# A change to a kernel

A Trainium2 kernel in Tile. Each change is traced through the code before it is run; then its result is given, and at the end why.

## The inputs

From the reference program:

~~~python
D_MODEL = 1024
BATCH = 1
SEQ = 256
DEPTH = 2
F32 = jnp.float32
GRID_W = 64
CTX_LEN = 256
EPS = 1e-6
LRU_WIDTH = D_MODEL // 2
LRU_BLOCKS = 8
LRU_BLOCK = LRU_WIDTH // LRU_BLOCKS
LRU_C = 8.0
CONV_W = 4
CONV_PAD = (2, 1)
GLA_HEADS = 4
GLA_DK = 64
GLA_DV = 128
GLA_KEY = GLA_HEADS * GLA_DK
GLA_VAL = GLA_HEADS * GLA_DV
GLA_RANK = 16
GLA_TAU = 16.0
GLA_CHUNK = 64
MIX_WIDTH = LRU_WIDTH + GLA_VAL
EVEN_SPLITS = (LRU_WIDTH, LRU_WIDTH, GLA_KEY, GLA_KEY, GLA_VAL, GLA_VAL, GLA_RANK, GLA_RANK)
EVEN_IN = sum(EVEN_SPLITS)
ATT_HEADS = 8
KV_HEADS = 2
Q_PER_KV = ATT_HEADS // KV_HEADS
HEAD_DIM = 128
ROPE_THETA = 10000.0
Q_BLOCK = 128
QKV_SPLITS = (ATT_HEADS * HEAD_DIM, KV_HEADS * HEAD_DIM, KV_HEADS * HEAD_DIM)
QKV_WIDTH = sum(QKV_SPLITS)
N_GROUPS = 4
EXPERTS_PER_GROUP = 4
N_EXPERTS = N_GROUPS * EXPERTS_PER_GROUP
EXPERT_HIDDEN = 512
TOP_K = 2
kernel_name = "hybrid_rglru_gla_gqa_hmoe_dit"
~~~

The reference program's inputs, by name, type and shape:

~~~text
x: float32 [1, 256, 1024]
c: float32 [1, 1024]
ctx: float32 [1, 256, 1024]
c_ctx: float32 [1024]
norm1: float32 [2, 1024]
norm2: float32 [2, 1024]
w_ada: float32 [2, 1024, 6144]
b_ada: float32 [2, 6144]
ev_w_in: float32 [1, 1024, 2592]
ev_conv_w: float32 [1, 4, 512]
ev_conv_b: float32 [1, 512]
ev_lru_wa: float32 [1, 2, 8, 64, 64]
ev_lru_ba: float32 [1, 2, 512]
ev_lru_wi: float32 [1, 2, 8, 64, 64]
ev_lru_bi: float32 [1, 2, 512]
ev_lru_lam: float32 [1, 2, 512]
ev_gla_wg: float32 [1, 2, 16, 256]
ev_gla_bg: float32 [1, 2, 256]
ev_gla_norm: float32 [1, 128]
ev_w_out: float32 [1, 1024, 1024]
od_w_qkv: float32 [1, 1024, 1536]
od_q_norm: float32 [1, 128]
od_k_norm: float32 [1, 128]
od_w_o: float32 [1, 1024, 1024]
moe_wg: float32 [2, 1024, 4]
moe_bg: float32 [2, 4]
moe_we: float32 [2, 1024, 16]
moe_be: float32 [2, 16]
moe_w1: float32 [2, 16, 1024, 512]
moe_w3: float32 [2, 16, 1024, 512]
moe_w2: float32 [2, 16, 512, 1024]
~~~

## The kernel

This version passes the check below. Parts that the changes do not touch are left out, as marked.

~~~python
from contextlib import ExitStack
import numpy as np
import concourse.bass as bass
import concourse.tile as tile
from concourse import mybir
from concourse._compat import with_exitstack
from concourse.masks import make_identity
F32 = mybir.dt.float32
F32R = mybir.dt.float32r
BF16 = mybir.dt.bfloat16
I32 = mybir.dt.int32
AF = mybir.ActivationFunctionType
# ... lines 13 to 16 left out
P = 128
# ... lines 18 to 20 left out
EPS = 1e-6
NE = 16
NU = 12
BIG = 8
SEQ = (0, 8, 1, 2, 9, 3, 4, 10, 5, 6, 7, 11)
# ... lines 26 to 92 left out
ZY = 1
# ... lines 94 to 113 left out
        self.tc, self.engine, self.on = tc, engine, False
# ... lines 115 to 123 left out
def backbone(ctx, tc, I, out):
# ... lines 125 to 128 left out
        for e, nm in ((act, "a"), (dve, "d"), (pool, "g"), (pe, "p"), (sp, "s")):
            e.on = nm in names
    const = ctx.enter_context(tc.tile_pool(name="const", bufs=1))
    rt = ctx.enter_context(tc.tile_pool(name="rt", bufs=1))
    raw_p = ctx.enter_context(tc.tile_pool(name="raw", bufs=N_RAW))
    split_p = ctx.enter_context(tc.tile_pool(name="split", bufs=N_SPLIT))
    acc_p = ctx.enter_context(tc.tile_pool(name="acc", bufs=N_ACC, space=PSUM))
    aux_p = ctx.enter_context(tc.tile_pool(name="aux", bufs=3, space=PSUM))
    ada_p = ctx.enter_context(tc.tile_pool(name="ada", bufs=1, space=PSUM))
    dram = ctx.enter_context(tc.tile_pool(name="dram", bufs=1, space=DRAM))
    def acc():
        return acc_p.tile([P, 512], F32, tag="acc", name="acc")
# ... lines 141 to 143 left out
    slots = [(split_p, ("hi", "lo"))] * N_ADA + [(raw_p, "raw")] * N_RAW
# ... lines 145 to 181 left out
                r = Pair(*(pl.tile([P, 1024], F32R, tag=t, name="raw").bitcast(F32) for t in tag))
# ... lines 183 to 190 left out
                r = pl.tile([P, 2048], F32, tag=tag, name="raw")
# ... lines 192 to 277 left out
        where.update((key, n) for n, (key, _) in enumerate(order))
# ... lines 279 to 301 left out
    ident = const.tile([P, P], F32, name="ident")
# ... lines 303 to 313 left out
    act.activation(ce, cv, AF.Exp, scale=-1.0)
# ... lines 315 to 323 left out
    def rsqrt(dst, ssum, n, scale):
        v = const.tile([P, n], F32, tag="rs_v", name="rs_v", bufs=3)
        dve.tensor_scalar(v, ssum, scale, EPS, op0=ALU.mult, op1=ALU.add)
        rsqrt_of(dst, v, n)
    def rsqrt_of(dst, v, n):
        t = const.tile([P, n], F32, tag="rs_t", name="rs_t", bufs=3)
        pool.tensor_tensor(dst, v, half_neg[:, 0:n], op=ALU.pow)
        dve.tensor_tensor(t, dst, dst, op=ALU.mult)
        dve.scalar_tensor_tensor(t, t, -0.5, v, op0=ALU.mult, op1=ALU.mult)
        dve.scalar_tensor_tensor(dst, t, 1.5, dst, op0=ALU.add, op1=ALU.mult)
# ... lines 334 to 336 left out
            ada_ps["ps"] = ada_p.tile([P, 512], F32, tag="ada", name="ada")
        ps, b = ada_ps["ps"], 3 * l + j
# ... lines 339 to 351 left out
        for _ in range(min(n, len(ada_todo))):
# ... lines 353 to 362 left out
            ad0_ps[n] = ada_p.tile([P, 512], F32, tag="ada", name="ad0")
# ... lines 364 to 371 left out
        ps = []
# ... lines 373 to 386 left out
        ps = aux()
# ... lines 388 to 433 left out
    def split(src, on_act=True):
        hi = split_p.tile([P, 1024], F32R, tag="hi", name="whi")
        lo = split_p.tile([P, 1024], F32R, tag="lo", name="wlo")
# ... lines 437 to 454 left out
        pe.matmul(ps, a[0], b[0], start=first, stop=False)
        pe.matmul(ps, a[0], b[1], start=False, stop=False)
        pe.matmul(ps, a[1], b[0], start=False, stop=last)
# ... lines 458 to 466 left out
    def unit_cols(name, b, hT, done, tokens_still, tiles=range(4), halves=(0, 1), after=None, on_act=True,
# ... lines 468 to 470 left out
        if by_tile:
            parts = []
            for h in halves:
                raw = feed((name, b, h))
# ... lines 475 to 486 left out
        for n, h in enumerate(halves):
            raw = feed((name, b, h))
# ... lines 489 to 506 left out
    def norm_T(hp, wide):
        ss = hp.tile([P, 4], F32, name="ss1")
        rs = hp.tile([P, 4], F32, name="rs1")
# ... lines 510 to 516 left out
            jk = split_p.tile([P, D], F32R, tag="hi", name="jk")
# ... lines 518 to 527 left out
        ps, rows = aux(), tmp("rows")
# ... lines 529 to 558 left out
    def first_unit(hT, parts, done):
# ... lines 560 to 566 left out
            x, y = raws[n // 2][:, n % 2 * 1024:(n % 2 + 1) * 1024], split_p.tile([P, 1024], F32R, tag="hi", name="whi")
# ... lines 568 to 570 left out
            y = split_p.tile([P, 1024], F32R, tag="lo", name="wlo")
# ... lines 572 to 590 left out
        x, hi = weights_hi(0)
# ... lines 592 to 594 left out
        for n in range(3):
# ... lines 596 to 600 left out
            x, hi = weights_hi(n + 1)
# ... lines 602 to 670 left out
        for nm, m, c, b in (("A2", n2, 0, 3 * l + 2), ("B2", mod[l], 2, 3 * l + 1)):
# ... lines 672 to 679 left out
        ps = aux()
# ... lines 681 to 684 left out
        ps = aux()
# ... lines 686 to 696 left out
    def route(l, NT, tmp, stream, h2_of, router):
# ... lines 698 to 700 left out
        pl = ada_p.tile([P, 512], F32, tag="ada", name="pl") if l else acc()
# ... lines 702 to 776 left out
        def scale(t):
            rss[t] = rt.tile([P, 1], F32, tag=f"r2{t}", name="r2")
            rsqrt_of(rss[t], ssq[:, t0 + t, 1:2], 1)
        def tile_(t, late=False):
            i = stream(t)
            if l:
                for h in range(2):
                    sl = slice(h * 512, (h + 1) * 512)
                    x = xres[:, t0 + t, sl].rearrange("q (p k) -> q p k", k=4)
                    hi, lo = (v[:, t, sl].rearrange("q (k p) -> q p k", k=4) for v in h2_of(t))
# ... lines 787 to 814 left out
        R.tile, R.logits, R.scale, R.halves_0 = tile_, both, scale, halves_0
        R.finish = lambda early=None: route_end(R, l, NT, early)
        return R
    def route_end(R, l, NT, early=None):
# ... lines 819 to 857 left out
        def units(counts):
            cf, rank, cap = (rt.tile([P, NE], F32, tag=nm, name=nm) for nm in ("cf", "rank", "cap"))
            R.unit, R.half = (rt.tile([P, NE], F32, name=nm) for nm in ("unit", "half"))
            big = square_of(aux()[:, 0:NE * NE])
            dve.tensor_tensor(cf, counts, cfb, op=ALU.add)
            ci, cj = (cf.unsqueeze(d).to_broadcast([P, NE, NE]) for d in (2, 1))
            dve.tensor_tensor(big, cj, ci, op=ALU.is_gt)
            dve.tensor_reduce(rank, big, axis=AX.X, op=ALU.add)
            dve.tensor_scalar(cap, rank, float(BIG), None, op0=ALU.is_ge)
            dve.tensor_scalar(R.half, rank, float(BIG + 4), None, op0=ALU.is_ge)
            dve.tensor_scalar(cap, cap, -float(P // 2), float(P), op0=ALU.mult, op1=ALU.add)
            dve.scalar_tensor_tensor(R.unit, R.half, -4.0, rank, op0=ALU.mult, op1=ALU.add)
            R.rank = rank
            return cap
        def experts():
            big, of = square_of(aux()[:, 0:NE * NE]), rt.tile([P, NE], F32, tag="of", name="of")
# ... lines 874 to 914 left out
            small = split_p.tile([P, 1024], F32R, tag="hi", name="oh").bitcast(BF16)
# ... lines 916 to 962 left out
        def prepare(room=None):
# ... lines 964 to 970 left out
            if l == 0:
                at = R.Mf.rearrange("p t g e -> p t (g e)")
                dve.tensor_tensor(at, pos, cap.unsqueeze(1).to_broadcast([P, NT, NE]), op=ALU.subtract)
            for k in range(2):
# ... lines 975 to 977 left out
                row = rt.tile([P, NT], F32, tag=f"dst{k}", name=f"dst{k}")
                dve.tensor_scalar(row, tid[:, 0:NT], float(k * NTK), None, op0=ALU.add)
                w_ = row, wq[k].rearrange("p t o -> p (t o)"), tid[:, 0:NT]
                for n, x in zip((1, 2, 0), w_):
                    dve.tensor_tensor(v[:, :, n, :], M[k], x.unsqueeze(2).to_broadcast([P, NT, NE]), op=ALU.mult)
                R.vals.append(v)
        def tables(base, nm):
            ps, ne = aux(), R.vals[0].shape[3]
            for n in range(2 * NT):
                t, k = n // 2, n % 2
                oh = rt.tile([P, P], F32, tag="oh", name="oh", bufs=N_OH)
                dve.tensor_scalar(oh, iota, float(base), R.pk[k][:, t, :], op0=ALU.add, op1=ALU.is_equal)
                pe.matmul(ps[:, 0:3 * ne], oh, R.vals[k][:, t].rearrange("p a e -> p (a e)"),
                          start=(n == 0), stop=(n == 2 * NT - 1))
            w = rt.tile([P, ne], F32, tag=nm + "w", name=nm + "w")
            ix = rt.tile([P, 2 * ne], I32, tag=nm + "i", name=nm + "i")
            far = rt.tile([P, 2 * ne], F32, tag=nm + "f", name=nm + "f")
# ... lines 995 to 1002 left out
    def gather(l, dst, idx):
        n = h2d[l].shape[0]
        pool.indirect_dma_start(out=dst, out_offset=None, in_=h2d[l],
# ... lines 1006 to 1011 left out
    def spare(l, wk, d4, e, jx, jw, nb=2, c2=None):
# ... lines 1013 to 1021 left out
        for hf in range(2):
            ps = aux()
            for kk in range(4):
                k = 4 * hf + kk
                pe.transpose(ps[:, kk * P:(kk + 1) * P], xg[:, k * P:(k + 1) * P], ident)
            if c2 is None:
                act.activation(xT[:, hf * 512:(hf + 1) * 512], ps, AF.Copy)
# ... lines 1029 to 1034 left out
        for m in range(4):
            ps = aux()
            for n, w in enumerate((I["w1"], I["w3"])):
# ... lines 1038 to 1049 left out
            sl = wk.tile([P, 512], F32, tag="sl", name="slv", bufs=nb)
            act.activation(sl[:, 0:P], ps[:, 0:P], AF.Silu)
            dve.tensor_tensor(he[:, m, :], sl[:, 0:P], ps[:, P:2 * P], op=ALU.mult)
        ps = aux()
        for k in range(4):
            pe.transpose(ps[:, k * P:(k + 1) * P], he[:, k, :], ident)
        hT = wk.tile([P, 512], F32, tag="sl", name="hTv", bufs=nb)
        act.activation(hT, ps, AF.Copy)
        y = d4("yv")
        for m in range(4):
            wt = d4("wv")
            src = I["w2"][l, bass.ds(e, 1)].rearrange("o (k p) n -> (o p) k n", p=P)
# ... lines 1062 to 1066 left out
            act.activation(y[:, m * 256:(m + 1) * 256], ps[:, 0:256], AF.Copy, scale=cw)
        scatter(l, ci[:, 1:2], y)
    pa = ExitStack()
    hp = pa.enter_context(tc.tile_pool(name="hp", bufs=1))
    tp = pa.enter_context(tc.tile_pool(name="tp", bufs=N_TMP0))
    wp = pa.enter_context(tc.tile_pool(name="wp", bufs=N_WIDE))
    raw2_p = ctx.enter_context(tc.tile_pool(name="raw2", bufs=N_RAW2, side="right", reuse_waits="tile"))
    def tmp(name="t"):
        return tp.tile([P, 512], F32, tag="t", name=name)
    def wide(name="w"):
        if name in IN_B.split():
            return raw2_p.tile([P, 2048], F32, tag="raw", name=name).rearrange("p (m n) -> p m n", m=4)
        return wp.tile([P, 4, 512], F32, tag="w", name=name)
    pcol = hp.tile([P, 4, 12], F32, name="pcol")
    sp.dma_start(pcol, I["pcol"])
    for t in range(4):
        src = I["ctx"] if t < 2 else I["x"]
        sp.dma_start(xres[:, t, :], src[(t % 2) * P:(t % 2 + 1) * P, :])
    hb = hp.tile([P, 4, 4], F32, name="hb")
    dve.tensor_scalar(hb, pcol[:, :, 5:9], 0.5, None, op0=ALU.mult)
# ... lines 1087 to 1089 left out
    act.activation(e_, e_, AF.Exp, scale=-1.0)
# ... lines 1091 to 1104 left out
    slots += [(raw2_p, "raw")] * N_RAW2
# ... lines 1106 to 1108 left out
    def take_xa(m, ps):
        act.activation(xa[:, m, :], ps, AF.Copy)
# ... lines 1111 to 1117 left out
    def lru(d):
        th, a, b, q = (wide(n + str(d)) for n in ("th", "a", "b", "q"))
        for m in range(4):
            blk = slice(m * P, (m + 1) * P)
# ... lines 1122 to 1124 left out
            act.activation(th[:, m, :], pr, AF.Tanh, scale=0.5, bias=hb[:, m, d:d + 1])
            act.activation(b[:, m, :], pi, AF.Tanh, scale=0.5, bias=hb[:, m, 2 + d:3 + d])
            act.activation(a[:, m, :], th[:, m, :], AF.Exp, scale=nsp4[:, m, d:d + 1], bias=nsp4[:, m, d:d + 1])
            act.activation(th[:, m, :], th[:, m, :], AF.Tanh, scale=sp4[:, m, d:d + 1], bias=sp4[:, m, d:d + 1])
# ... lines 1129 to 1131 left out
        act.activation(q, q, AF.Sqrt, scale=0.25)
        for m in range(4):
# ... lines 1134 to 1137 left out
            else:
                for s, init in ((0, 0.0), (256, h[:, 0:1])):
                    sl = slice(s, s + 256)
# ... lines 1141 to 1148 left out
    sp.dma_start(gbc, I["gbc"])
    gnb = hp.tile([P, P], F32, name="gnb")
    sp.dma_start(gnb, I["gnb"])
    msk = hp.tile([P, 2, P], I32, name="msk")
    sp.dma_start(msk, I["gmask"])
    wlr = hp.tile([P, KD, 32], F32, name="wlr")
    sp.dma_start(wlr, I["w_lr"])
    wg4 = tmp("wg4")
    sp.dma_start(wg4, I["wg4"])
    lru(0)
    z_todo = list(range(8))
    def zeros(at):
# ... lines 1161 to 1165 left out
        for _ in range(n):
            i = z_todo.pop(0)
            (act, pool)[Z_Q].dma_start(yd[0][i * P:(i + 1) * P, :].rearrange("p (c n) -> p c n", n=512),
                                       zero.unsqueeze(1).to_broadcast([P, 2, 512]))
    zeros(0)
    qk = wide("qk")
    def take_qk(m, ps):
        with tc.high_priority():
            act.activation(qk[:, m, :], ps, AF.Copy)
    pin("qk")
# ... lines 1176 to 1185 left out
    act.activation(lrp, plr, AF.Copy)
    az, mz = wide("az"), wide("mz")
    for n in range(4):
# ... lines 1189 to 1191 left out
        bias = gbc[:, d, ct:ct + 1]
        act.activation(az[:, n, :], pz, AF.Abs, bias=bias)
        dve.tensor_scalar(mz[:, n, :], pz, bias, 0.0, op0=ALU.add, op1=ALU.min)
    act.activation(az, az, AF.Exp, scale=-1.0)
    act.activation(az, az, AF.Ln, bias=1.0)
# ... lines 1197 to 1201 left out
    for n in range(4):
        r = slice(None) if n < 2 else slice(None, None, -1)
        dve.tensor_tensor(mz[:, n, :], mz[:, n, :], az[:, n, :], op=ALU.subtract)
# ... lines 1205 to 1208 left out
    for d in range(2):
        dd = slice(2 * d, 2 * d + 2)
        g4 = g[:, dd, :].rearrange("p n (c i) -> p (n c) i", i=CH)
        last = g4[:, :, CH - 1:CH] if d == 0 else g4[:, :, 0:1]
        dve.tensor_tensor(kd[:, dd, :].rearrange("p n (c i) -> p (n c) i", i=CH), g4,
                          last.to_broadcast([P, 16, CH]), op=ALU.subtract)
        act.activation(kd[:, dd, :], kd[:, dd, :], AF.Exp, scale=-1.0 / 16)
        act.activation(dec[:, dd, :], last.rearrange("p (n c) o -> p n (c o)", n=2), AF.Exp, scale=1.0 / 16)
        dve.tensor_tensor(kd[:, dd, :], kd[:, dd, :], qk[:, 2:4, :], op=ALU.mult)
        act.activation(kg[:, dd, :], g[:, dd, :], AF.Exp, scale=-1.0 / 16)
        pool.tensor_tensor(kg[:, dd, :], kg[:, dd, :], qk[:, 2:4, :], op=ALU.mult)
        act.activation(qg[:, dd, :], g[:, dd, :], AF.Exp, scale=1.0 / 16)
        dve.scalar_tensor_tensor(qg[:, dd, :], qg[:, dd, :], 0.125, qk[:, 0:2, :], op0=ALU.mult, op1=ALU.mult)
    zeros(1)
    vt = wide("v")
    def take_v(m, ps):
        with tc.high_priority():
            act.activation(vt[:, m, :], ps, AF.Copy)
# ... lines 1227 to 1230 left out
    for n in range(4):
        ps = aux()
        for t in range(4):
            pe.transpose(ps[:, t * P:(t + 1) * P], kd[:, n, t * P:(t + 1) * P], ident)
        act.activation(kdT[:, n, :], ps, AF.Copy)
    S = {}
    for d in range(2):
        seq = list(range(8)) if d == 0 else [3, 2, 1, 0, 7, 6, 5, 4]
        for ct in range(2):
            n4 = 2 * d + ct
            dsb = [aux(), aux()]
            for c in seq[:-1]:
                pr, t = c % 2, c // 2
                row = slice(pr * CH, (pr + 1) * CH)
# ... lines 1245 to 1262 left out
    def take_r(m, ps):
        th = sg[:, m, :]
        act.activation(th, ps, AF.Tanh, scale=0.5)
        dve.scalar_tensor_tensor(th, th, 1.0, ps, op0=ALU.add, op1=ALU.mult)
        th3 = th.rearrange("p (h e) -> p h e", h=4)
        dve.scalar_tensor_tensor(th3, th3, 0.5, gnb.unsqueeze(1).to_broadcast([P, 4, P]),
# ... lines 1269 to 1275 left out
    half = [slice(pr * CH, (pr + 1) * CH) for pr in range(2)]
    for tpr in range(2):
        at = {}
        for d in range(2):
            ps = [aux(), aux()]
            for ti in range(2):
                tok = slice((2 * tpr + ti) * P, (2 * tpr + ti + 1) * P)
# ... lines 1283 to 1293 left out
            for pr in range(2):
# ... lines 1295 to 1297 left out
                if not G_HALF:
                    dve.copy_predicated(av, msk[:, d:d + 1, :].to_broadcast([P, 4, P]), pv)
                else:
                    for cp, hc in enumerate(half):
                        dve.copy_predicated(av[hc, :, hc], msk[hc, d:d + 1, hc].to_broadcast([CH, 4, CH]),
# ... lines 1303 to 1305 left out
        ps = [aux(), aux()]
        for ti in range(2):
            t = 2 * tpr + ti
            for ct in range(2):
                reg = slice((2 * ti + ct) * P, (2 * ti + ct + 1) * P)
# ... lines 1311 to 1323 left out
        for pr in range(2):
            o, jk = ob[:, 2 * tpr + pr, :], tmp("jk")
            act.activation(o, ps[pr], AF.Copy)
            for ti in range(2):
                for ct in range(2):
                    reg = slice((2 * ti + ct) * P, (2 * ti + ct + 1) * P)
                    n = (2 * tpr + ti) * 4 + 2 * ct + pr
                    act.activation(jk[:, 0:P], o[:, reg], AF.Square, accum_out=oss[:, n:n + 1])
    rsqrt(ors, oss, 16, 1.0 / P)
# ... lines 1333 to 1335 left out
    for t in range(4):
        for h in range(4):
            n = 4 * t + h
            ct, pr = h // 2, h % 2
            reg = slice((2 * (t % 2) + ct) * P, (2 * (t % 2) + ct + 1) * P)
            hs_ = slice(h * P, (h + 1) * P)
            dve.scalar_tensor_tensor(yb[:, t, hs_], ob[:, 2 * (t // 2) + pr, reg], ors[:, n:n + 1],
                                     sg[:, t, hs_], op0=ALU.mult, op1=ALU.mult)
# ... lines 1344 to 1347 left out
    def take_ga(m, ps):
        x2, x3 = tmp("ga2"), tmp("ga3")
        act.activation(x2, ps, AF.Square)
        dve.tensor_scalar(x2, x2, 0.044715, 1.0, op0=ALU.mult, op1=ALU.add)
        dve.tensor_tensor(x3, x2, ps, op=ALU.mult)
        act.activation(x3, x3, AF.Tanh, scale=GELU_C)
        dve.scalar_tensor_tensor(x3, x3, 1.0, ps, op0=ALU.add, op1=ALU.mult)
        dve.scalar_tensor_tensor(ya[:, m, :], x3, 0.5, ya[:, m, :], op0=ALU.mult, op1=ALU.mult)
    unit_cols("w_in", 4, hT, take_ga, False, after=ada_in)
    for b in range(4):
        ps = aux()
        for t in range(4):
            pe.transpose(ps[:, t * P:(t + 1) * P], yb[:, t, b * P:(b + 1) * P], ident)
        act.activation(mhi[:, 4 + b, :], ps, AF.Copy)
        dve.tensor_tensor(mlo[:, 4 + b, :], ps, mhi[:, 4 + b, :].bitcast(F32), op=ALU.subtract)
    for m in range(4):
        act.activation(mhi[:, m, :], ya[:, m, :], AF.Copy)
        dve.tensor_tensor(mlo[:, m, :], ya[:, m, :], mhi[:, m, :].bitcast(F32), op=ALU.subtract)
    pin("mix")
    load_router()
    for t in range(4):
        src = I["ctx"] if t < 2 else I["x"]
# ... lines 1370 to 1384 left out
    for n in range(2):
        def add_res(t, ps, n=n):
            y = tmp("y")
            sl = slice(n * 512, (n + 1) * 512)
# ... lines 1389 to 1391 left out
            if n == 1:
                if t == LATE_T:
                    late_h2[0](1)
                R.scale(t)
# ... lines 1396 to 1409 left out
    if N_SP0:
        more_slots(split_p, N_SP0, ("hi", "lo"))
# ... lines 1412 to 1416 left out
    xh_p = ctx.enter_context(tc.tile_pool(name="xh", bufs=2, reuse_waits="tile"))
    parts_p = pm.enter_context(tc.tile_pool(name="parts", bufs=N_PARTS, reuse_waits="tile"))
# ... lines 1419 to 1423 left out
    xg01 = parts_p.tile([P, 2048], F32, tag="raw", name="xg01")
    act.activation(xg01.rearrange("p (n s) -> p n s", s=P), iota.unsqueeze(1).to_broadcast([P, 16, P]), AF.Copy, scale=0.0)
    xs, hs = {}, {}
# ... lines 1427 to 1454 left out
    def prep_x(i):
        xg = xgs.pop(i)
        two = SEQ[i] >= BIG
        xh = xh_p.tile([P, KD, P], F32 if two else F32R, tag="xh", name="xf" if two else "xh")
        xl = None if two else xh_p.tile([P, KD, P], F32R, tag="xl", name="xl")
        for hf in range(2):
            ps = aux()
            for kk in range(4):
                k = 4 * hf + kk
                pe.transpose(ps[:, kk * P:(kk + 1) * P], xg[:, k * P:(k + 1) * P], ident)
            a = xh[:, 4 * hf:4 * hf + 4, :].rearrange("p k n -> p (k n)")
            act.activation(a, ps, AF.Copy)
            if not two:
                b = xl[:, 4 * hf:4 * hf + 4, :].rearrange("p k n -> p (k n)")
                dve.tensor_tensor(b, ps, a.bitcast(F32), op=ALU.subtract)
        xs[i] = xh, xl
    def halves(ps, lhsT, raws, sl, first, last):
        for o in range(2):
            c = slice(o * (P // 2), (o + 1) * (P // 2))
# ... lines 1474 to 1491 left out
    def hidden(i, n, h):
        if h == 0:
            hs[i, n] = acc()
        xh, xl = xs[i]
        if SEQ[i] >= BIG:
            raws = [feed((n, 0, i, o, h)) for o in range(2)]
            for kk in range(4):
                k = 4 * h + kk
                halves(hs[i, n], xh[:, k, :], raws, slice(kk * 512, (kk + 1) * 512), k == 0, k == KD - 1)
            return
        for q, wh, wl in quarters(i, n, h):
            for kk in range(2):
                k = 4 * h + 2 * q + kk
                mm3(hs[i, n], (xh[:, k, :], xl[:, k, :]), [x[:, kk * 512:(kk + 1) * 512] for x in (wh, wl)],
# ... lines 1506 to 1509 left out
    def last_tokens(i):
        u = slice(SEQ[i], SEQ[i] + 1)
# ... lines 1512 to 1520 left out
    def turn_last(i):
        ps = aux()
        for t in range(4):
            pe.transpose(ps[:, t * P:(t + 1) * P], last_ow[:, (i - NU + N_LAST) * 512 + t * P:][:, 0:P], ident)
        act.activation(back[i - NU], ps, AF.Copy)
# ... lines 1526 to 1550 left out
    if CAP:
        state["cap"] = where["w_qkv", 2, 0] + CAP - 1 - KA0
    def get_parts():
        state["cap"] = len(order)
        for t in F_ORDER:
            if t < N_PARTS:
                pt = parts_p.tile([P, 2048], F32, tag="raw", name="pt")
                parts[t] = fetch_moe(0, {"ya": pt[:, 0:D], "yb": pt[:, D:2 * D]}.get, t, 4)
            else:
                parts[t] = fetch_moe(0, d4, t, 4)
    def merge(t):
        ya, yb = parts[t]
        dve.tensor_tensor(ya, ya, yb, op=ALU.add)
        for n in range(2):
            sl = slice(n * 512, (n + 1) * 512)
# ... lines 1566 to 1569 left out
    state["lo"] = dve
    for e in range(NU):
        two = SEQ[e] >= BIG
# ... lines 1573 to 1577 left out
        sl = wk.tile([P, 512], F32, tag="sl", name="sl")
        act.activation(sl, hs[e, 0], AF.Silu)
# ... lines 1580 to 1582 left out
        with high_if(HE):
            dve.tensor_tensor(he.rearrange("q k p -> q p k"), sl.rearrange("q (p k) -> q p k", k=4),
                              hs[e, 1].rearrange("q (p k) -> q p k", k=4), op=ALU.mult)
        if e + 1 < NU:
            hidden(e + 1, 0, 0)
        ps = aux()
        for k in range(4):
            pe.transpose(ps[:, k * P:(k + 1) * P], he[:, k, :], ident)
        hh = wk.tile([P, 512], F32 if two else F32R, tag="hh", name="hf" if two else "hh")
        if not two:
            hl = wk.tile([P, 512], F32R, tag="hl", name="hl")
        with high_if(HE):
            act.activation(hh, ps, AF.Copy)
            if not two:
                dve.tensor_tensor(hl, ps, hh.bitcast(F32), op=ALU.subtract)
# ... lines 1598 to 1602 left out
        py = [acc(), acc()]
        for h in range(2):
            if two:
                raws = [feed((2, 0, e, o, h)) for o in range(2)]
                for n in range(2):
                    for kk in range(2):
                        k = 2 * h + kk
                        halves(py[n], hh[:, k * P:(k + 1) * P], raws,
                               slice(kk * D + n * 512, kk * D + (n + 1) * 512), k == 0, k == 3)
            else:
                for q, wh, wl in quarters(e, 2, h):
                    k = 2 * h + q
                    ks = slice(k * P, (k + 1) * P)
                    for n in range(2):
                        ws = slice(n * 512, (n + 1) * 512)
# ... lines 1618 to 1632 left out
        if e >= NU - N_LAST:
            yh, yl = last_y[e] = [wk.tile([P, D], F32R, tag="d4", name="yl", bufs=N_D4) for _ in range(2)]
            for n in range(2):
                sl = slice(n * 512, (n + 1) * 512)
                act.activation(yh[:, sl], py[n], AF.Copy, scale=wgt[:, SEQ[e]:SEQ[e] + 1])
                dve.scalar_tensor_tensor(yl[:, sl], py[n], wgt[:, SEQ[e]:SEQ[e] + 1], yh[:, sl].bitcast(F32),
                                         op0=ALU.mult, op1=ALU.subtract)
        else:
            y = d4("y")
            for n in range(2):
                act.activation(y[:, n * 512:(n + 1) * 512], py[n], AF.Copy, scale=wgt[:, SEQ[e]:SEQ[e] + 1])
            scatter(0, ix[:, NU + SEQ[e]:NU + SEQ[e] + 1], y)
    def finish_moe(t):
        for n in range(2):
            sl = slice(n * 512, (n + 1) * 512)
# ... lines 1648 to 1655 left out
            square(t, n, wk.tile([P, 512], F32, tag=("sl", "he")[n], name="jk"))
    A1, B1 = A1B1
    hs1 = [{}, {}]
    def norm1(s, tiles, xn_of, v_of):
        xn = {}
        for t in tiles:
            rs = rt.tile([P, 1], F32, tag=f"r1{t}", name="r1")
            rsqrt_of(rs, ssq[:, t, 1:2], 1)
            xn[t] = xn_of(t)
            if s in XN_ACT:
                act.activation(xn[t], xres[:, t, :], AF.Copy, scale=rs)
            elif s in XN_POOL:
                pool.tensor_scalar(xn[t], xres[:, t, :], rs, None, op0=ALU.mult)
            else:
                dve.tensor_scalar(xn[t], xres[:, t, :], rs, None, op0=ALU.mult)
        for k2 in range(0, KD, 2):
            ps = aux()
            for k in (k2, k2 + 1):
                for n, t in enumerate(tiles):
                    c = 256 * (k - k2) + n * P
                    pe.transpose(ps[:, c:c + P], xn[t][:, k * P:(k + 1) * P], ident)
            for k in (k2, k2 + 1):
                v = v_of()
                if s in N1_ACT:
                    act.activation(v, ps[:, 256 * (k - k2):256 * (k - k2) + 256], AF.Identity,
                                   scale=A1[:, k, s:s + 1], bias=B1[:, k, s:s + 1])
# ... lines 1682 to 1684 left out
                for n, t in enumerate(tiles):
                    hi, lo = (x[t][:, k, :] for x in hs1)
                    act.activation(hi, v[:, n * P:(n + 1) * P], AF.Copy)
                    (pool if (s, k % 2) in LO_POOL else dve).tensor_tensor(
                        lo, v[:, n * P:(n + 1) * P], hi.bitcast(F32), op=ALU.subtract)
    hi_ = ExitStack()
    if FIN_HIGH:
        hi_.enter_context(tc.high_priority())
    pin("fin")
    finish_moe(0)
    finish_moe(1)
    ada_go(KA0)
    if GATE:
        state["one"] = wk.tile([P, 512], F32, tag=("sl", "he")[GATE - 1], name="one")[:, 0:1]
        act.activation(state["one"], ones, AF.Copy)
    for t in range(2):
        for n in range(2):
            hs1[n][t] = xh_p.tile([P, KD, P], F32R, tag=("xh", "xl")[n], name="h1")
    norm1(1, (0, 1), lambda t: parts[t][0], lambda: wk.tile([P, 256], F32, tag="v", name="v", bufs=N_V))
    if FIN_HIGH == 1:
        hi_.close()
    finish_moe(2)
    finish_moe(3)
    hi_.close()
    ada_go(KA)
    pm.close()
    pb = ExitStack()
# ... lines 1712 to 1721 stand in the diff
        for t in (2, 3):
            hs1[n][t] = h[:, :, (t - 2) * P:(t - 1) * P]
    raw4_p = ctx.enter_context(tc.tile_pool(name="raw4", bufs=N_RAW4, side="right", reuse_waits="tile"))
    pin("n10")
    norm1(0, (2, 3), lambda t: xp.tile([P, D], F32, tag="xn", name="xn"),
          lambda: xp.tile([P, 256], F32, tag="v", name="v"))
    class Tokens:
        def __init__(self, tiles):
            self.tiles = tiles
        def __getitem__(self, key):
            _, k, t = key
            return self.tiles[t.start // P][:, k, :]
    hT = [Tokens(x) for x in hs1]
    px.close()
    tp1 = pb.enter_context(tc.tile_pool(name="tp1", bufs=N_TMP1, reuse_waits="tile"))
    p2 = ExitStack()
# ... lines 1738 to 1769 stand in the diff
        return [pl.tile(shape, F32R, name=name + x) for x in "hl"]
    def put(dst, src, at=lambda x: x):
        hi = at(dst[0])
        act.activation(hi, src, AF.Copy)
        if len(dst) == 2:
            dve.tensor_tensor(at(dst[1]), src, hi.bitcast(F32), op=ALU.subtract)
    def mm(ps, a, b, first=True, last=True):
        if len(a) == 2:
            mm3(ps, a, b, first, last)
        else:
            pe.matmul(ps, a[0], b[0], start=first, stop=last)
    kT = parts_of(hp2, [P, 2, 512], "kT", S3)
# ... lines 1782 to 1793 stand in the diff
            more_slots(xh_p, 2, ("xh", "xl"))
        if R4_AT == n:
            more_slots(raw4_p, N_RAW4)
    slots_at(0)
    state["high"] = HIGH_KV
    state["lo"] = (dve, pool)[KV_POOL]
    pin("kv")
    los[:] = LO_KV
    unit_cols("w_qkv", 2, hT, take_kv, True, by_tile=True)
    state["high"] = True
    state["lo"] = dve
# ... lines 1805 to 1813 stand in the diff
                    pe.transpose(pt[:, h * P:(h + 1) * P], z[:, h * P:(h + 1) * P], ident)
                qT[b, t] = parts_of(hp2, [P, 512], f"qT{b}{t}", S3)
                put(qT[b, t], pt)
            pending.append(turn)
        return f
    pin("q")
# ... lines 1820 to 1825 stand in the diff
    ada_go(Q1)
    flush()
    los[:] = LO_W
    pin("att")
# ... lines 1830 to 1836 stand in the diff
        mm(ps, [x[:, (h % 4) * P:(h % 4 + 1) * P] for x in qT[h // 4, t]], [x[:, h // 4, :] for x in kT])
# ... lines 1838 to 1846 stand in the diff
        g, p = h // 4, prob.pop((h, t))
        pt = aux()
        for k in range(4):
            pe.transpose(pt[:, k * P:(k + 1) * P], p[:, k * P:(k + 1) * P], ident)
        if t == 2:
            pT[h] = [[tp1.tile([P, 512], F32R, tag="t", name="pT") if V3 else tmp1("pT") for _ in range(1 + V3)]
                     for _ in range(2)]
        for k in range(2):
            put(pT[h][k], pt[:, k * 256:(k + 1) * 256].rearrange("p (k n) -> p k n", k=2),
                lambda x: x.rearrange("p (k n) -> p k n", k=2)[:, :, (t - 2) * P:(t - 1) * P])
        if t == 3:
            def out_():
                po = acc()
                q = pT.pop(h)
                for k in range(4):
                    mm(po[:, 0:256], [x[:, k, g * P:(g + 1) * P] for x in vv],
                       [x[:, (k % 2) * 256:(k % 2 + 1) * 256] for x in q[k // 2]], k == 0, k == 3)
                act.activation(ohi[:, h, :], po[:, 0:256], AF.Copy)
                dve.tensor_tensor(olo[:, h, :], po[:, 0:256], ohi[:, h, :].bitcast(F32), op=ALU.subtract)
            pending.append(out_)
    items = [(h, t) for h in range(8) for t in (2, 3)]
    for n in range(ATT_LAG):
        scores(*items[n])
    for n, it in enumerate(items):
        if n + ATT_LAG < len(items):
            scores(*items[n + ATT_LAG])
        flush()
# ... lines 1874 to 1876 left out
        if left > 8 >= len(ada_todo) or n == 0 and left <= 8:
            g1 = rows(tmp1, 0, 4, mod[1], 0)
        if left and not ada_todo:
            n2 = scale2(tmp1, 1)
# ... lines 1881 to 1886 left out
    h2s = [h2_p.tile([P, 2, D], F32R, name="h2" + n) for n in ("hi", "lo")]
# ... lines 1888 to 1892 left out
    tmp3 = tmp1
    pin("wo")
    for n in range(2):
        if n == 0:
            R = route(1, 2, tmp3, lambda t: 0, lambda t: h2s, router)
        def add_res1(t, ps, n=n):
# ... lines 1899 to 1903 left out
            if n == 1:
                R.scale(t)
# ... lines 1906 to 1917 left out
    def one_hots(q):
        oh, es = h2_p.tile([P, 2, 4, HC], F32R, tag="oh", name="oh", bufs=1), slice(4 * q, 4 * q + 4)
        for t in range(2):
            dve.scalar_tensor_tensor(oh[:, t], iota[:, 0:HC].unsqueeze(1).to_broadcast([P, 4, HC]), 1.0,
                                     pm_[:, t, es].unsqueeze(2).to_broadcast([P, 4, HC]), op0=ALU.add, op1=ALU.is_equal)
# ... lines 1923 to 1930 left out
    more_slots(split_p, N_SPLIT, ("hi", "lo"))
# ... lines 1932 to 1937 left out
    for k in range(2):
        dst = wt if k == 0 else tw
        dve.tensor_tensor(dst, R.M[k], R.wq[k].to_broadcast([P, 2, NE]), op=ALU.mult)
# ... lines 1941 to 1946 left out
    def gather_quad(q, k2, bank):
# ... lines 1948 to 1952 left out
        oh, ps = OH[q], bank()
# ... lines 1954 to 1958 left out
        for n, k in enumerate((k2, k2 + 1)):
            v, (A2, B2) = ps[:, n * 256:(n + 1) * 256], (c2[m][:, k, :] for m in ("A2", "B2"))
            act.activation(x[k // 4][:, k % 4, :], v, AF.Identity, scale=A2, bias=B2)
        for o in range(2):
            xT[2 * q + o] = [x[k // 4][:, k % 4, o * P:(o + 1) * P] for k in range(KD)]
    def back_pair(p):
        ps, es = ada_p.tile([P, 512], F32, tag="ada", name="cT"), slice(2 * p, 2 * p + 2)
        ohs = [OH[p // 2][:, t, 2 * (p % 2):2 * (p % 2) + 2, :].bitcast(F32).rearrange("p e s -> p (e s)")
               for t in range(2)]
        for t in range(2):
            pe.transpose(ps[:, t * P:(t + 1) * P], ohs[t], ident)
# ... lines 1970 to 1972 left out
        act.activation(ct_, ps[:, 0:256], AF.Copy)
# ... lines 1974 to 1978 left out
        return ada_p.tile([P, 512], F32, tag="ada", name="gat")
# ... lines 1980 to 2017 left out
    def half_of(p, n, h, between=None):
# ... lines 2019 to 2021 left out
        for kk in range(4):
            k = 4 * h + kk
            both(hs2[p, n], p, xT[p][k], raws, slice(kk * 512, (kk + 1) * 512), k == 0, k == KD - 1)
# ... lines 2025 to 2030 left out
    for p in range(NE // 2):
# ... lines 2032 to 2039 left out
        sl, he = (wk.tile([P, 512], F32, tag="y", name=nm, bufs=4) for nm in ("sl", "he"))
# ... lines 2041 to 2048 left out
        def turn_he():
            ps = ada_p.tile([P, 512], F32, tag="ada", name="heT")
            for k in range(4):
                pe.transpose(ps[:, k * P:(k + 1) * P], he[:, k, :], ident)
            act.activation(sl, ps, AF.Copy)
# ... lines 2054 to 2059 left out
        py = [aux(), aux()]
        for h in range(2):
            raws = [feed((2, 1, 2 * p + o, h)) for o in range(2)]
            for i in range(4):
                n, kk = (i % 2, i // 2) if p >= NE // 2 - KKM else (i // 2, i % 2)
                k = 2 * h + kk
                both(py[n], p, sl[:, k * P:(k + 1) * P], raws,
                     slice(kk * D + n * 512, kk * D + (n + 1) * 512), k == 0, k == 3)
            more(4 + 2 * h)
        ys = []
        for n in range(2):
            yh, yl = (wk.tile([P, 512], F32R, tag="y", name=nm, bufs=4) for nm in ("yh", "yl"))
            dve.scalar_tensor_tensor(py[n], py[n], ws, g2[n], op0=ALU.mult, op1=ALU.mult)
            act.activation(yh, py[n], AF.Copy)
            dve.tensor_tensor(yl, py[n], yh.bitcast(F32), op=ALU.subtract)
# ... lines 2075 to 2084 left out
    for n in range(2):
        for t in range(2):
            sl = slice(n * 512, (n + 1) * 512)
            x = xres[:, 2 + t, sl]
            dve.tensor_tensor(x, x, total[t][n], op=ALU.add)
            (sp, act)[t].dma_start(out[0, t * P:(t + 1) * P, sl], x)
    pm.close()
_OUT_SHAPE = (1, 256, 1024)
def _layout(i):
    f = {}
    f["x"] = i["x"].reshape(256, D)
    f["ctx"] = i["ctx"].reshape(256, D)
    f["cvec"] = np.stack([i["c"].reshape(P, KD), i["c_ctx"].reshape(P, KD)], axis=-1)
    f["w_ada"] = i["w_ada"]
    f["b1c"] = i["b_ada"][0, 0:2 * D].reshape(2, KD, P).transpose(2, 0, 1)
    f["n1c"] = i["norm1"].reshape(2, KD, P).transpose(2, 0, 1)
    n2 = np.zeros((2, P, 512), np.float32)
    ba = np.zeros((2, P, 512), np.float32)
    for c in range(4):
        for s in range(2):
            for l in range(2):
                if c < 2:
                    n2[l, 32 * c + 2 * (3 * l + 2) + s] = i["norm2"][l, c * 512:(c + 1) * 512]
                for j in range(3):
                    ba[l, 32 * c + 2 * (3 * l + j) + s] = i["b_ada"].reshape(2, 3, 4, 512)[l, j, c]
    f["n2rows"] = n2
    f["bada"] = ba
    def units(w, cols):
        w = w.reshape(KD, P, -1).transpose(1, 0, 2)
        return np.stack([w[:, :, c:c + 512].reshape(P, KD * 512) for c in cols])
    w = i["ev_w_in"][0]
# ... lines 2116 to 2129 stand in the diff
        pc[:, :, n] = r.reshape(4, P).T
    f["pcol"] = pc
    f["gbc"] = i["ev_gla_bg"][0].reshape(2, 2, P).transpose(2, 0, 1)
    wg = np.zeros((P, 2, 256), np.float32)
    for c in range(4):
        for d in range(2):
            wg[32 * c + 16 * d:32 * c + 16 * d + 16, d] = i["ev_gla_wg"][0, d]
    f["wg4"] = wg.reshape(P, 512)
    f["gnb"] = np.broadcast_to(i["ev_gla_norm"][0], (P, P))
    bd = np.zeros((2, 2, P, 4, P), np.float32)
    for g, nm in enumerate(("ev_lru_wa", "ev_lru_wi")):
        for n in range(8):
            r = 64 * (n % 2)
            bd[g, :, r:r + 64, n // 2, r:r + 64] = i[nm][0, :, n]
    f["bd"] = bd.reshape(2, 2, P, 512).transpose(2, 1, 0, 3).reshape(P, 4, 512)
    j, q = np.arange(P)[:, None], np.arange(P)[None, :]
    same = j // CH == q // CH
    f["gmask"] = np.stack([same & (j <= q), same & (j >= q)], axis=1).astype(np.int32)
    rw = np.zeros((2, P, KD, 20), np.float32)
    for nm, cs in (("moe_wg", slice(0, 4)), ("moe_we", slice(4, 20))):
        rw[0, :, :, cs] = i[nm][0].reshape(KD, P, -1).transpose(1, 0, 2)
        rw[1, :, :, cs] = i[nm][1].reshape(2, P, 4, -1).transpose(1, 0, 2, 3).reshape(P, KD, -1)
    f["rw"] = rw.transpose(1, 0, 2, 3)
    rb = np.concatenate([i["moe_bg"], i["moe_be"]], axis=1)
    f["rb"] = np.broadcast_to(rb[None], (P, 2, 20))
    q = np.arange(4)
    f["upm"] = np.broadcast_to((q[None, :] >= q[:, None]).astype(np.int32), (P, 4, 4))
    f["iota"] = np.broadcast_to(np.arange(P).astype(np.float32), (P, P))
    f["tid"] = (np.arange(P)[:, None] + P * np.arange(4)[None] + 1).astype(np.float32)
    rows = np.stack([np.concatenate([f["tid"], f["tid"]], 1), np.concatenate([f["tid"], f["tid"] + NTOK], 1)], -1)
    f["rows4"] = np.concatenate([rows // 32 * 32, rows % 32], -1).astype(np.float32)
    for n in ("w1", "w3", "w2"):
        f[n] = i["moe_" + n]
    return {k: np.ascontiguousarray(v) for k, v in f.items()}
def kernel(**inputs):
    import concourse.bacc as bacc
    from concourse.bass_utils import run_bass_kernel_spmd
    feeds = _layout({k: np.asarray(v) for k, v in inputs.items()})
# ... lines 2168 to 2175 left out
~~~

## The check

Each version is built for the chip and then run in the instruction-level simulator with its race detector on. The run must end, and the outputs must be finite and agree with the reference within bounds. A version can fail by a data race, a semaphore race, a deadlock, NaN or inf, wrong values, a read of memory that it has not written, or a refusal by the build. The simulator fills memory that was never written with NaN and refuses most reads of bytes that still belong to an earlier tile. Tile gives a tile its slot at its first write; tiles of one tag take their slots in the order in which the code first writes them, while other ready work may be reordered; a deadlock over slots is found when the kernel is built.

## Change 1, to the kernel above

~~~diff
--- before.py
+++ after.py
@@ -1712,10 +1712,9 @@
     hp1 = pb.enter_context(tc.tile_pool(name="hp1", bufs=1, reuse_waits="tile"))
     px = ExitStack()
     xp = px.enter_context(tc.tile_pool(name="xn", bufs=4, reuse_waits="tile"))
-    rope = hp1.tile([P, 2, 2, 64], F32, name="rope")
-    act.dma_start(rope, I["rope"])
-    qkn = hp1.tile([P, 2, P], F32, name="qkn")
-    act.dma_start(qkn, I["qkn"])
+    qkc = hp1.tile([P, 2], F32, name="qkc")
+    act.dma_start(qkc, I["qkc"])
+    turns = [hp1.tile([P, 2, 2, P], F32, name="turns") for _ in range(2)]
     raw3_p = ctx.enter_context(tc.tile_pool(name="raw3", bufs=2, side="right", reuse_waits="tile"))
     for n in range(2):
         h = raw3_p.tile([P, KD, 256], F32R, tag="raw", name="h1")
@@ -1738,32 +1737,25 @@
     hp2 = p2.enter_context(tc.tile_pool(name="hp2", bufs=1, reuse_waits="tile"))
     def tmp1(name="t"):
         return tp1.tile([P, 512], F32, tag="t", name=name)
-    def heads(raw, w, n, t):
-        hs_ = hp1.tile([P, n], F32, tag="hs", name="hs", bufs=4)
-        rs = hp1.tile([P, n], F32, tag="hr", name="hr", bufs=4)
+    rope, qkn = (tmp1(n).rearrange("p (c t j) -> p c t j", c=2, t=2) for n in ("rope", "qkn"))
+    act.dma_start(rope, I["rope"])
+    act.dma_start(qkn, I["qkn"])
+    for w in range(2):
+        dve.tensor_tensor(turns[w], rope, qkn[:, w].unsqueeze(2).to_broadcast([P, 2, 2, P]), op=ALU.mult)
+    def squares(raw, n, ss):
         y = tmp1("hy")
         for h in range(n):
-            act.activation(y[:, h * P:(h + 1) * P], raw[:, h * P:(h + 1) * P], AF.Square, accum_out=hs_[:, h:h + 1])
-        rsqrt(rs, hs_, n, 1.0 / P)
-        for h in range(n):
-            sl = slice(h * P, (h + 1) * P)
-            dve.scalar_tensor_tensor(y[:, sl].rearrange("p (two j) -> p j two", two=2),
-                                     raw[:, sl].rearrange("p (j two) -> p j two", two=2), rs[:, h:h + 1],
-                                     qkn[:, w, :].rearrange("p (j two) -> p j two", two=2),
-                                     op0=ALU.mult, op1=ALU.mult)
-        if t < 2:
-            return y
-        z, a, b = (y, tmp1("ha"), tmp1("hb")) if ZY else (tmp1("hz"), tmp1("ha"), tmp1("hb"))
-        y4, z4, a4, b4 = (x[:, 0:n * P].rearrange("p (h two j) -> p h two j", h=n, two=2) for x in (y, z, a, b))
-        co, si = (rope[:, t - 2, k:k + 1, :].to_broadcast([P, n, 64]) for k in range(2))
-        x1, x2 = y4[:, :, 0, :], y4[:, :, 1, :]
-        dve.tensor_tensor(a4[:, :, 0, :], x1, co, op=ALU.mult)
-        dve.tensor_tensor(a4[:, :, 1, :], x1, si, op=ALU.mult)
-        pool.tensor_tensor(b4[:, :, 0, :], x2, si, op=ALU.mult)
-        pool.tensor_tensor(b4[:, :, 1, :], x2, co, op=ALU.mult)
-        dve.tensor_tensor(z4[:, :, 0, :], a4[:, :, 0, :], b4[:, :, 0, :], op=ALU.subtract)
-        dve.tensor_tensor(z4[:, :, 1, :], a4[:, :, 1, :], b4[:, :, 1, :], op=ALU.add)
-        return z
+            act.activation(y[:, h * P:(h + 1) * P], raw[:, h * P:(h + 1) * P], AF.Square, accum_out=ss[:, h:h + 1])
+        return y
+    def turned_by(raw, w, n, t, a):
+        b = tmp1("hb")
+        x, a4, b4 = (v[:, 0:n * P].rearrange("p (h two j) -> p h two j", h=n, two=2) for v in (raw, a, b))
+        co, si = (turns[w][:, k, t - 2].rearrange("p (two j) -> p two j", two=2).unsqueeze(1)
+                  .to_broadcast([P, n, 2, 64]) for k in range(2))
+        dve.tensor_tensor(a4, x, co, op=ALU.mult)
+        dve.tensor_tensor(b4, x[:, :, ::-1, :], si, op=ALU.mult)
+        dve.tensor_tensor(a[:, 0:n * P], a[:, 0:n * P], b[:, 0:n * P], op=ALU.add)
+        return a
     def parts_of(pl, shape, name, three):
         if not three:
             return [pl.tile(shape, F32, name=name)]
@@ -1782,12 +1774,24 @@
     vv = parts_of(hp2, [P, 4, 256], "vv", V3)
     def take_kv(t, ps):
         put(vv, ps[:, 256:512], lambda x: x[:, t, :])
-        z = heads(ps[:, 0:256], 1, 2, t)
+        hs_, rs = (hp1.tile([P, 2], F32, tag=nm, name=nm, bufs=4) for nm in ("hs", "hr"))
+        y = squares(ps, 2, hs_)
+        rsqrt(rs, hs_, 2, 1.0 / P)
+        z = turned_by(ps, 1, 2, t, tmp1("ha")) if t >= 2 else ps
+        for g in range(2):
+            sl = slice(g * P, (g + 1) * P)
+            act.activation(y[:, sl], z[:, sl], AF.Copy, scale=rs[:, g:g + 1])
         def turn():
             pt = aux()
             for g in range(2):
-                pe.transpose(pt[:, g * P:(g + 1) * P], z[:, g * P:(g + 1) * P], ident)
-            put(kT, pt[:, 0:256].rearrange("p (g n) -> p g n", g=2), lambda x: x[:, :, t * P:(t + 1) * P])
+                pe.transpose(pt[:, g * P:(g + 1) * P], y[:, g * P:(g + 1) * P], ident)
+            hi, lo = (x[:, :, t * P:(t + 1) * P] for x in kT)
+            pt = pt[:, 0:256].rearrange("p (g n) -> p g n", g=2)
+            if t >= 2:
+                put(kT, pt, lambda x: x[:, :, t * P:(t + 1) * P])
+            else:
+                act.activation(hi, pt, AF.Copy, scale=qkc[:, 1:2])
+                dve.scalar_tensor_tensor(lo, pt, qkc[:, 1:2], hi.bitcast(F32), op0=ALU.mult, op1=ALU.subtract)
         pending.append(turn)
     def slots_at(n):
         if XH_AT == n:
@@ -1805,9 +1809,15 @@
     state["one"] = None
     slots_at(1)
     qT = {}
+    qs, qr = (hp1.tile([P, 2, 2, 4], F32, name=nm) for nm in ("qs", "qr"))
+    def norms_q(b):
+        ss, dst = (x[:, b].rearrange("p t h -> p (t h)") for x in (qs, qr))
+        v = const.tile([P, 8], F32, tag="rs_v", name="rs_v", bufs=3)
+        dve.tensor_scalar(v, ss, P * EPS, None, op0=ALU.add)
+        rsqrt_of(dst, v, 8)
     def take_q(b):
         def f(t, ps):
-            z = heads(ps, 0, 4, t)
+            z = turned_by(ps, 0, 4, t, squares(ps, 4, qs[:, b, t - 2]))
             def turn():
                 pt = aux()
                 for h in range(4):
@@ -1820,6 +1830,7 @@
     los[:] = LO_Q
     for b in range(2):
         unit_cols("w_qkv", b, hT, take_q(b), True, (2, 3), by_tile=True)
+        norms_q(b)
         ada_go(KQ)
         if b == 0:
             slots_at(2)
@@ -1830,7 +1841,6 @@
     slots_at(3)
     ohi = raw3_p.tile([P, KD, 256], F32R, tag="raw", name="ohi")
     olo = raw3_p.tile([P, KD, 256], F32R, tag="raw", name="olo")
-    SC = float(P) ** -0.5
     prob, pT = {}, {}
     def scores(h, t):
         ps = acc()
@@ -1838,9 +1848,10 @@
         mx = hp1.tile([P, 1], F32, tag="mx", name="mx", bufs=4)
         sm = hp1.tile([P, 1], F32, tag="sm", name="sm", bufs=4)
         dve.tensor_reduce(mx, ps, axis=AX.X, op=ALU.max)
-        dve.tensor_scalar(mx, mx, -SC, None, op0=ALU.mult)
+        sc = qr[:, h // 4, t - 2, h % 4:h % 4 + 1]
+        dve.scalar_tensor_tensor(mx, mx, -1.0, sc, op0=ALU.mult, op1=ALU.mult)
         p = prob[h, t] = tmp1("p")
-        act.activation(p, ps, AF.Exp, scale=SC, bias=mx, accum_out=sm)
+        act.activation(p, ps, AF.Exp, scale=sc, bias=mx, accum_out=sm)
         dve.reciprocal(sm, sm)
         dve.tensor_scalar(p, p, sm, None, op0=ALU.mult)
     def values(h, t):
@@ -2116,14 +2127,19 @@
     f["w_in"] = units(w, (0, 1024, 1536, 2048, 512))
     f["w_lr"] = w.reshape(KD, P, -1).transpose(1, 0, 2)[:, :, 2560:2592]
     f["w_out"] = units(i["ev_w_out"][0], (0, 512))
-    f["w_qkv"] = units(i["od_w_qkv"][0], (0, 512, 1024))
+    apart = np.concatenate([np.arange(0, P, 2), np.arange(1, P, 2)])
+    cols = np.arange(1536)
+    cols[:1280] = (np.arange(0, 1280, P)[:, None] + apart[None]).reshape(-1)
+    f["w_qkv"] = units(i["od_w_qkv"][0][:, cols], (0, 512, 1024))
     f["w_o"] = units(i["od_w_o"][0], (0, 512))
     fr = np.float32(10000.0) ** (-np.arange(32, dtype=np.float32) / np.float32(32))
     tt = np.arange(256)
     ang = np.concatenate([(tt // 64).astype(np.float32)[:, None] * fr, (tt % 64).astype(np.float32)[:, None] * fr], 1)
-    f["rope"] = np.stack([np.cos(ang), np.sin(ang)], 1).astype(np.float32).reshape(2, P, 2, 64).transpose(1, 0, 2, 3)
-    qk = np.concatenate([i["od_q_norm"], i["od_k_norm"]])
-    f["qkn"] = np.broadcast_to(qk[None], (P, 2, P))
+    co, si = (g(ang).astype(np.float32).reshape(2, P, 64) for g in (np.cos, np.sin))
+    f["rope"] = np.stack([np.concatenate([co, co], 2), np.concatenate([-si, si], 2)]).transpose(2, 0, 1, 3)
+    qk = np.concatenate([i["od_q_norm"], i["od_k_norm"]])[:, apart]
+    f["qkn"] = np.broadcast_to(np.stack([qk, np.roll(qk, 64, 1)], 1)[None], (P, 2, 2, P))
+    f["qkc"] = qk.T
     pc = np.zeros((P, 4, 12), np.float32)
     rows = [*i["ev_conv_w"][0], i["ev_conv_b"][0], *i["ev_lru_ba"][0], *i["ev_lru_bi"][0], *i["ev_lru_lam"][0]]
     for n, r in enumerate(rows):
~~~

### Trace

1. The hunks in order.
 - `hp1` (bufs=1): `rope` and `qkn` are removed. `qkc` [P,2] and two tiles `turns`, [P,2,2,P] F32 (512 words, 2 KiB per partition each), are added.
 - `heads` goes. `rope` and `qkn` become `tmp1` tiles (pool `tp1`, tag "t"), and `squares` and `turned_by` are added.
 - `take_kv`: the norm is applied by two ScalarE copies into `y`; `turn` scales by `qkc` for context tokens.
 - New `qs`, `qr` [P,2,2,4] and `norms_q`; `take_q` leaves q unnormalised.
 - `norms_q(b)` is called after each q unit.
 - `SC` goes; `scores` scales by `sc` from `qr`.
 - `_layout`: q and k columns are de-interleaved; `rope`, `qkn` and `qkc` get new layouts.

2. Layout arithmetic. `apart` lists 0,2,..,126,1,3,..,127. `cols[:1280]` covers ten heads of 128 (eight q, two k), and v stays in place. `co` and `si` are (2,128,64); concatenated they are (2,128,128), stacked (2,2,128,128), and transposed to [p,c,t,j]. That matches `rearrange("p (c t j) -> p c t j", c=2, t=2)` on 512 words. `qkn` is (P, w, c, 128), and `qkn[:, w].unsqueeze(2)` is [P,2,1,128], which broadcasts to [P,2,2,P]. Shapes agree.

3. Is the rotation right? With c=0 the table is [co·w1, co·w2]. With c=1 it is [-si·w2, si·w1], since `np.roll(qk, 64, 1)` swaps the halves. `turned_by` adds x·c0 and swapped(x)·c1: the first half is x1·w1·co − x2·w2·si, the second x2·w2·co + x1·w1·si. These are the old `z4` results without the factor `rs`. The q·k product is unchanged by a permutation common to both sides.

4. Is the softmax scale kept? `norms_q` forms v = ss + P·EPS, so `qr` = (P(mean+EPS))^-0.5, which is the old rs times P^-0.5. `sc` is positive, so max·(−sc) is the right bias. `sc` is [P,1] in SBUF: column `h // 4, t - 2, h % 4` of `qr`, written by `norms_q(b)` from the sums that `squares(..., qs[:, b, t - 2])` puts in `qs`, for b = h//4. For h=0,t=2 that is `qr[:,0,0,0]`; for h=7,t=3 it is `qr[:,1,1,3]`. Both `norms_q` calls precede `scores`, so every byte has a writer.

5. K side. For t=0 and t=1, `z` is `ps`, `y` becomes ps·rs, and after the transpose the partition is the head dimension, so `qkc[:, 1:2]` (the k norm in `apart` order) is the proper per-partition scale. For t=2 and t=3 the weight sits in `turns[1]`. `hi, lo` needs two parts in `kT`; the line setting `S3` is left out, so nothing is charged there.

6. Operand legality. `turned_by` has DVE read `raw` from PSUM and `co` or `si` from SBUF: one PSUM tensor input, within the limit in the Trainium skill's PSUM page. The old form gave pool only SBUF operands, and the new one moves that work to DVE. The patterns have a partition dimension and three free ones; the reversed dimension `::-1` is a step along the partition. `y` is overwritten by ScalarE after its squares, an ordered rewrite tracked on the same tile.

7. Slots of `tp1`. `rope` and `qkn` take two "t" slots, first written by the two DMAs. Their last readers are meant to be the two multiplies in `for w in range(2)`. So those slots come free only when both `turns` have been written.

8. Slots of `turns`. The line is `turns = [hp1.tile([P, 2, 2, P], F32, name="turns") for _ in range(2)]`. Is each call given its own slot? No tag and no `bufs` is passed, and the pool has bufs=1. Tiles with neither tag nor offset take their tag from their name, and tiles of one tag that pass no `bufs` share the `bufs` slots that the pool gives a tag. The rest of the code fits that rule: wherever several untagged tiles must live together their names differ, as in `name=name + x` in `parts_of`, `name="h2" + n`, and `name=nm` for `qs` and `qr`. Here both tiles carry "turns", so the pair has one 2 KiB slot.

9. Run that by hand. w=0: DVE writes `turns[0]`, which takes the only slot. w=1: the write of `turns[1]` is its first and needs the slot, so it waits for the release of `turns[0]`, which depends on all accessors. Those accessors are the reads `turns[w][:, k, t - 2]` with w=0, reached only from `turned_by(ps, 0, 4, t, ...)` in `take_q`, for b=0 and b=1, t=2 and t=3.

10. Could the scheduler let the q work go first and thereby free the slot? The k path at t=2 calls `turned_by(ps, 1, 2, t, tmp1("ha"))`. Its tile "ha" has tag "t", and its first write, `dve.tensor_tensor(a4, x, co, ...)`, reads `turns[1]`. The q path's `squares` tile "hy" has the same tag "t" and comes later in code order. Tiles of one tag are first written in that order, so the q "hy" cannot be written before the k "ha". The q read of `turns[0]` needs that q "hy" as its output `a`.

11. The cycle: `turns[1]` write → release of `turns[0]` → q `turned_by` → q "hy" slot → earlier k "ha" first write → `turns[1]` write. More `tp1` slots do not cut it, because the link is order of first writes, not count. The `rope` and `qkn` tiles are held by the stuck multiply as well.

12. Remaining places. In `norms_q`, `v` is [P,8] under tag "rs_v" with bufs=3, an existing tag already used at n=16; `half_neg[:, 0:8]` lies within the 16 columns the `rsqrt(ors, oss, 16, ...)` call reads. `qkc` is [P,2], loaded from a (128,2) array, and written by its DMA before `turn` reads it. `hs`/`hr` keep 4 buffers and are now always [P,2].

13. Forecast. The arithmetic, layout and operands hold, and no unwritten read was found. The one fault is the single slot behind two simultaneously live `turns` tiles, and it holds on every schedule. It should be met when the kernel is built, as a deadlock over slots. The residual doubt is whether the builder separates same-named tiles made in a comprehension.

Verdict before the run: it deadlocks (chance of passing: 7 in 100).

### Result

The version deadlocked.

~~~text
DeadlockException: Deadlock detected!
Tile turns_5709 (needed by I-5814, InstTensorTensor from kernel.py::118) is waiting for a slot of tag 'turns' (without tag= or offset=, a tile's tag is its name) of pool 'hp1' (bufs=1); all of that tag's slots are held by turns_5708.
Tile acc_6136 (needed by I-6158, InstMatmult from kernel.py::118) is waiting for a slot of tag 'acc' (without tag= or offset=, a tile's tag is its name) of pool 'acc' (bufs=4); all of that tag's slots are held by acc_5820, acc_5821, acc_6021, acc_6022.
Tile pl_6786 (needed by I-6871, InstMemset from kernel.py::118) is waiting for a slot of tag 'ada' of pool 'ada' (bufs=1); all of that tag's slots are held by ada_6418.
Tile whi_6794 (needed by I-6796, InstActivation from kernel.py::118) is waiting for a slot of tag 'hi' of pool 'split' (bufs=4); all of that tag's slots are held by whi_6140, whi_6144, whi_6150, whi_6154.
Tile raw_6803 (needed by I-6804, InstDMACopy from kernel.py::118) is waiting for a slot of tag 'raw' (without tag= or offset=, a tile's tag is its name) of pool 'raw' (bufs=4); all of that tag's slots are held by raw_6386, raw_6478, raw_6512, raw_6784.
Tile raw_6874 (needed by I-6875, InstDMACopy from kernel.py::118) is waiting for a slot of tag 'raw' (without tag= or offset=, a tile's tag is its name) of pool 'raw2' (bufs=3); all of that tag's slots are held by raw_6419, raw_6453, raw_6600.
Tile raw_7673 (needed by I-7675, InstDMACopy from kernel.py::118) is waiting for a slot of tag 'xh' of pool 'xh' (bufs=2); all of that tag's slots are held by raw_6537, raw_6573.
Tile raw_7674 (needed by I-7676, InstDMACopy from kernel.py::118) is waiting for a slot of tag 'xl' of pool 'xh' (bufs=2); all of that tag's slots are held by raw_6538, raw_6574.
Tile raw_7705 (needed by I-7706, InstDMACopy from kernel.py::118) is waiting for a slot of tag 'raw' (without tag= or offset=, a tile's tag is its name) of pool 'raw4' (bufs=1); all of that tag's slots are held by raw_6634.
[cut]
~~~

## Trying a fix

Steps 8 to 11 found this fault. The message's first line matches them: `turns_5709` needs the one slot of tag 'turns' in `hp1` (bufs=1), held by `turns_5708`. The repair can supply two slots; distinct names give each tile its own tag.

~~~diff
--- before.py
+++ after.py
@@ -1715,5 +1715,5 @@
     qkc = hp1.tile([P, 2], F32, name="qkc")
     act.dma_start(qkc, I["qkc"])
-    turns = [hp1.tile([P, 2, 2, P], F32, name="turns") for _ in range(2)]
+    turns = [hp1.tile([P, 2, 2, P], F32, name=f"turns{w}") for w in range(2)]
     raw3_p = ctx.enter_context(tc.tile_pool(name="raw3", bufs=2, side="right", reuse_waits="tile"))
     for n in range(2):
~~~

With tags `turns0` and `turns1`, both products can be written while the other lives, so the cycle loses its first link and `rope` and `qkn` release their `tp1` slots. The pool grows by 2 KiB per partition over the failing version, and the left-out sizes do not show the room. A second fault, in space, in the left-out value of `S3` or in an operand pattern, may have been hidden. These doubts are moderate. Chance of passing: 77 in 100.

The patched version was refused by the build.

~~~text
ValueError: Not enough space for pool "hp2" with 28 kb per partition, max_allocated=0 in MemoryType.SB. There was 27.8125 kb per partition left
  Pool allocated at kernel.py:1737
  line 2189, in kernel: backbone(tc, aps, out)
~~~

### A second try, on top of the first

The first fault is gone: with tags `turns0` and `turns1` each tile has a slot of its own. The patch fell short in space, which the deadlock had hidden. The new message says that pool `hp2` needs 28 kb per partition and 27.8125 kb is left, so 192 bytes are missing. Each `turns` tile has 2 * 2 * 128 words of 4 bytes, 2 KiB; two take 4 KiB in `hp1`, where the old `rope` and `qkn` took 1 KiB each. A repair has to give back at least 192 bytes. Only `turns[1]` is read in `take_kv` and only `turns[0]` in `take_q`, so they need not live together. One slot suffices when `turns[0]` is made after the k unit. Reloading `rope` and `qkn` for it avoids holding two "t" slots of `tp1` through that unit.

~~~diff
--- before.py
+++ after.py
@@ -1715,5 +1715,5 @@
     qkc = hp1.tile([P, 2], F32, name="qkc")
     act.dma_start(qkc, I["qkc"])
-    turns = [hp1.tile([P, 2, 2, P], F32, name=f"turns{w}") for w in range(2)]
+    turns = {}
     raw3_p = ctx.enter_context(tc.tile_pool(name="raw3", bufs=2, side="right", reuse_waits="tile"))
     for n in range(2):
@@ -1738,9 +1738,11 @@
     def tmp1(name="t"):
         return tp1.tile([P, 512], F32, tag="t", name=name)
-    rope, qkn = (tmp1(n).rearrange("p (c t j) -> p c t j", c=2, t=2) for n in ("rope", "qkn"))
-    act.dma_start(rope, I["rope"])
-    act.dma_start(qkn, I["qkn"])
-    for w in range(2):
+    def make_turns(w):
+        rope, qkn = (tmp1(n).rearrange("p (c t j) -> p c t j", c=2, t=2) for n in ("rope", "qkn"))
+        act.dma_start(rope, I["rope"])
+        act.dma_start(qkn, I["qkn"])
+        turns[w] = hp1.tile([P, 2, 2, P], F32, name="turns")
         dve.tensor_tensor(turns[w], rope, qkn[:, w].unsqueeze(2).to_broadcast([P, 2, 2, P]), op=ALU.mult)
+    make_turns(1)
     def squares(raw, n, ss):
         y = tmp1("hy")
@@ -1809,4 +1811,5 @@
     state["one"] = None
     slots_at(1)
+    make_turns(0)
     qT = {}
     qs, qr = (hp1.tile([P, 2, 2, 4], F32, name=nm) for nm in ("qs", "qr"))
~~~

The single slot returns 2 KiB to the space before `hp2`, which leaves about 29.8 kb for its 28. The second `turns` write waits only for k reads that come earlier in code order, and the reloaded tables follow the k tiles in tag "t", so the old cycle does not return. What remains is a later pool that wants more room, an operand pattern or a value error first reached now. Those weigh moderately. Chance of passing: 77 in 100.

The patched version passed the check.

The run confirms that one "turns" slot, filled for k and then for q, builds and gives values within bounds; it was not run on a chip. The patch cures both faults. It gives up having both tables ready early and loads `rope` and `qkn` twice. "which the deadlock had hidden" is false: the second slot of the first try brought the shortage. "waits only for k reads" is false: it also waits for both reloads.

## Why change 1 failed

The rule that decides the case is that a tile without tag or offset takes its name as its tag, and the tiles of one tag that pass no `bufs` of their own share the pool's `bufs` slots. The deadlock message states it. Before the change, `rope` and `qkn` had different names in `hp1`, so each had a slot of its own.

The stalls named below the first line of the message (acc, ada, hi, raw and others) are probably consequences.

The second fault follows another rule: the slots of all tags in a pool add up, unless tiles pass offset=, and a pool opened while that pool is still open gets what is left. The first try gave each `turns` tile its own tag and so took 2 KiB more than the failing version, which has one slot for both. With that slot back, `hp2` finds 29.8125 kb and fits in it. A single slot is enough only if the first tile's last reader can run before the second tile's write and does not depend on it. Making `turns[0]` after the k unit supplies that order.

On a chip. The build stops while the instructions are being ordered, so no program exists and nothing reaches a chip.

The trace in hindsight. The forecast was right. Steps 8 to 11 decided it and hold: one name, bufs=1, one slot of 512 words. The message confirms that two same-named tiles made in a comprehension get no separate slots in a pool with bufs=1, which was the doubt left in step 13. It confirms the first link of the cycle; its printed part, which is cut, does not show the link through tag "t". In step 8 the naming habit in the code was used as support for the tag rule, and the message now states it. The trace did not add up the space that two `turns` slots would need, and the first try showed that they do not fit beside `hp2`. Step 5 rested on the left-out line that sets `S3`. The arithmetic of steps 2 to 5 was not run in the failing version, since the build stopped; the patched version keeps it and agrees with the reference within bounds.

To carry over. When a change creates several tiles of one tag, which is the name where neither tag nor offset is given, count how many must live at once against the `bufs` that the tiles pass or, where they pass none, the pool's `bufs`. Where a later tile has to reuse an earlier one's slot, follow the readers of the earlier tile to see whether any of them depends on the later one. Before giving each tile its own slot, add up the space left for the pools opened later; if it is short, see whether the uses can be put one after the other.
